# A change to a kernel

A Trainium2 kernel in raw Bass. Each change is traced through the code before it is run; then its result is given, and at the end why.

## The inputs

From the reference program:

~~~python
D_MODEL = 1024
BATCH = 1
SEQ = 512
DEPTH = 1
EPS = 1e-6
D_MIX = D_MODEL
RET_HEADS = 4
RET_DK = 128
RET_DV = 128
RET_WIDTH = RET_HEADS * RET_DV
RET_CHUNK = 128
RET_ROPE_THETA = 10000.0
DIFF_HEADS = 4
DIFF_DH = 64
DIFF_DV = 2 * DIFF_DH
DIFF_WIDTH = DIFF_HEADS * DIFF_DV
Q_BLOCK = 128
ROPE_THETA = 500000.0
ROT_DIM = DIFF_DH // 4
RET_Q = RET_HEADS * RET_DK
RET_K = RET_HEADS * RET_DK
RET_V = RET_HEADS * RET_DV
RET_G = RET_WIDTH
DIFF_Q = DIFF_HEADS * 2 * DIFF_DH
DIFF_K = DIFF_HEADS * 2 * DIFF_DH
DIFF_V = DIFF_HEADS * DIFF_DV
SPLITS = [RET_Q, RET_K, RET_V, RET_G, DIFF_Q, DIFF_K, DIFF_V]
D_IN_PROJ = sum(SPLITS)
N_EXPERTS = 32
TOP_K = 4
D_FF = D_MODEL
SWIGLU_LIMIT = 7.0
SWIGLU_ALPHA = 1.702
MOE_BLOCK = 128
kernel_name = "hybrid_retention_diffattn_moe_encoder"
~~~

The reference program's inputs, by name, type and shape:

~~~text
x: float32 [1, 512, 1024]
positions: int32 [1, 512]
norm1_w: float32 [1, 1024]
w_in: float32 [1, 1024, 3584]
ret_log_decay_fwd: float32 [1, 4]
ret_log_decay_bwd: float32 [1, 4]
ret_norm_w: float32 [1, 512]
q_norm_w: float32 [1, 64]
k_norm_w: float32 [1, 64]
lambda_q1: float32 [1, 64]
lambda_k1: float32 [1, 64]
lambda_q2: float32 [1, 64]
lambda_k2: float32 [1, 64]
diff_norm_w: float32 [1, 128]
w_out: float32 [1, 1024, 1024]
norm2_w: float32 [1, 1024]
w_router: float32 [1, 1024, 32]
b_router: float32 [1, 32]
w1: float32 [1, 32, 1024, 2048]
b1: float32 [1, 32, 2048]
w2: float32 [1, 32, 1024, 1024]
b2: float32 [1, 32, 1024]
~~~

## The kernel

This version passes the check below. Parts that the changes do not touch are left out, as marked.

~~~python
from contextlib import ExitStack
import concourse.bass as bass
from concourse import mybir
import numpy as np
P = 128
D = 1024
T = 512
NB = T // P
KD = D // P
HEADS = 4
DV = 128
DH = 64
ROT = DH // 4
NF8 = ROT // 2
NE = 32
TOPK = 4
W = 512
# ... lines 18 to 23 left out
CAP = 96
MAX_CHUNK = -(-T // CAP)
ASSIGNED = T * TOPK
MAX_OVER = 24
CHUNKS = 6
W1_COLS = [0, D, W, D + W]
ORDER = [0, 3, 5, 4, 1, 2]
FRONT_LOADS = [3, 3, 3, 0, 0, 0]
SLICES = 4
# ... lines 33 to 35 left out
for _n, _w in (("n1w", KD), ("n2w", KD), ("retw", HEADS), ("diffw", 1), ("invcol", 1), ("inv8", NF8), ("ldf", HEADS),
               ("ldb", HEADS), ("qw", DH), ("kw", DH), ("lam", 4 * DH), ("brt", NE)):
# ... lines 38 to 42 left out
C1 = 6.28125
C2 = float(np.float32(np.round((TWO_PI - C1) * 2**17) / 2**17))
C3 = float(np.float32(TWO_PI - C1 - C2))
MAGIC = 1.5 * 2.0**23
# ... lines 47 to 53 stand in the diff
        def sb(name, shape, dt=f32):
            return ctx.enter_context(nc.sbuf_tensor(name, shape, dt))
        def sem(name):
            return ctx.enter_context(nc.semaphore(name))
        ring = sb("ring", [P, RING, SLOT])
        X = sb("X", [P, NB, D])
        HT = sb("HT", [P, KD * T])
        hT = HT[:, :].rearrange("p (k t) -> p k t", k=KD)
# ... lines 62 to 69 stand in the diff
        small_used = [0]
        def tiny(*shape):
            n = int(np.prod(shape))
            a = small[:, small_used[0]:small_used[0] + n]
# ... lines 74 to 84 left out
        top8, topf, ev, gate4, esum = tiny(NB, 8), tiny(NB, 8), tiny(NB, TOPK), tiny(NB, TOPK), tiny(NB)
        idx8 = sb("idx8", [P, NB, 8], u32)
# ... lines 87 to 91 left out
        over_at = sb("over_at", [P, MAX_OVER + 1], i32)
        over_e = sb("over_e", [P, MAX_OVER], i32)
        place_idx, place_row = sb("place_idx", [P, 2], u32), sb("place_row", [P, 2], u32)
        arena = sb("arena", [P, 15872])
        def cut(at, n, *split):
            a = arena[:, at:at + n]
            if len(split) == 2:
                return a.rearrange("p (a b) -> p a b", a=split[0])
            if len(split) == 3:
                return a.rearrange("p (a b c) -> p a b c", a=split[0], b=split[1])
            return a
        def slots(s, n, parts):
            return ring[:, s:s + n, :].rearrange("p s c -> p (s c)").rearrange("p (a b) -> p a b", a=parts)
        NANG = T + NB * NF8
        rq, rk = cut(0, 2048, NB, W), cut(2048, 2048, NB, W)
        qrT, krT = cut(0, 2048, HEADS, T), cut(2048, 2048, HEADS, T)
        decay = cut(4096, HEADS * DIST, HEADS, DIST)
        h2T = cut(4096, 2048, 2, D)
        cosT, sinT = cut(7680, W), cut(8192, W)
        xs = cut(8704, 2048, 2, D)
        prob = cut(8704, 2048, 4, W)
        yrow = cut(8704, 2048, NB, W)
        ang, turns, red = cut(10752, NANG), cut(10752 + NANG, NANG), cut(10752 + 2 * NANG, 2 * NANG, 2, NANG)
        dist = cut(10752 + 4 * NANG, DIST)
        dtmp = cut(10752 + 4 * NANG + DIST, DIST)
        pos_sb = cut(4096, T + NB).bitcast(i32)
        ropet = cut(10752, 1024, 4, NB * 8 * NF8)
        amix = cut(10752, 1024, 2, W)
        std = cut(10752, 1024, 2, W)
        aT = cut(11776, 1024, 2, W)
        qsb = cut(12800, 1024, 2, W)
        roped = cut(13824, 1024, 2, W)
        sig = cut(12800, 2048)
        sqs = cut(14848, 1024)
        cs_row = sb("cs_row", [P, 2, NB * NF8])
        orow = slots(6, 1, NB)
        qdT = slots(7, 1, HEADS)
        kdT = slots(8, 1, HEADS)
        vd = slots(9, 1, NB)
        mixT = slots(8, 2, KD)
        vr = slots(10, 1, NB)
# ... lines 133 to 150 stand in the diff
        w_hi, w_lo = sb("w_hi", [P, SLICES, W], f32r), sb("w_lo", [P, SLICES, W], f32r)
        chosen = ring.rearrange("p s c -> p (s c)")[:, 0:NB * TOPK * D].rearrange("p (b k d) -> p b k d", b=NB, k=TOPK)
        ps = ctx.enter_context(nc.psum_tensor("ps", [P, 8, W], f32))
        x_in = [sem(f"x_in{b}") for b in range(NB)]
        par_in, pos_in, wr_in, b1_in, b2_in = sem("par_in"), sem("pos_in"), sem("wr_in"), sem("b1_in"), sem("b2_in")
        ring_in = [sem(f"ring_in{s}") for s in range(RING)]
        consts, consts0 = sem("consts"), sem("consts0")
        dve, act_own = sem("dve_chain"), sem("act_chain")
        sq_x, ms_x, sd_x, rs_x, xs_ready, xT_done, hT_ready = (sem(n) for n in (
            "sq_x", "ms_x", "sd_x", "rs_x", "xs_ready", "xT_done", "hT_ready"))
        red_ready, trig_ready, dexp_in, dexp_ready, lam_in, lam_exp = (sem(n) for n in (
            "red_ready", "trig_ready", "dexp_in", "dexp_ready", "lam_in", "lam_exp"))
        proj_done, proj_evac, sq_used, ms_q, sd_q, qk_ready = (sem(n) for n in (
            "proj_done", "proj_evac", "sq_used", "ms_q", "sd_q", "qk_ready"))
        qkT_done, qkT_evac, rot_done, rope_done = (sem(n) for n in ("qkT_done", "qkT_evac", "rot_done", "rope_done"))
        sc_done, max_ready, exp_done, comb_done, aT_done, aT_evac, av_done, o_evac, o_sq = (sem(n) for n in (
            "sc_done", "max_ready", "exp_done", "comb_done", "aT_done", "aT_evac", "av_done", "o_evac", "o_sq"))
        ms_o, sd_o, o_ready, mixT_done, mixT_ready = (sem(n) for n in ("ms_o", "sd_o", "o_ready", "mixT_done", "mixT_ready"))
        sig_g, st_done, std_ready, yv_done, y_evac, y_sq = (sem(n) for n in (
# ... lines 170 to 184 stand in the diff
             "hot_ready", "idx_done", "idx_ready", "hrT_done", "htE_ready", "up_done", "ub_ready", "glu_ready",
             "lin_ready", "gl_ready", "sg_ready", "act_ready", "acthi_ready", "actlo_ready", "whi_ready", "wlo_ready",
             "slice_used", "chunk_used", "y_ready", "sum_ready",
             "out_done"))
# ... lines 189 to 191 left out
        def bank(b, a=0, n=W):
            return ps[:, b, a:a + n]
        def wide(b):
            return ps[:, b:b + 2, :]
        def spread(ap, n):
            return ap.unsqueeze(len(ap.shape)).to_broadcast(list(ap.shape) + [n])
# ... lines 198 to 204 left out
        def pair(s):
            return ring[:, s:s + 2, :].rearrange("p s (k n) -> p (s k) n", n=W)
        def over_count(eng):
            return eng.value_load(over_at[0:1, MAX_OVER:MAX_OVER + 1], min_val=0, max_val=MAX_OVER)
        def further(eng, one_pass):
            eng.wait_ge(over_ready, 1)
            n_over = over_count(eng)
            with eng.If(n_over > 0):
                with eng.Fori(0, n_over) as j:
                    at = eng.value_load(over_at[0:1, bass.ds(j, 1)], min_val=0, max_val=MAX_CHUNK * NE - 1)
                    e = eng.value_load(over_e[0:1, bass.ds(j, 1)], min_val=0, max_val=NE - 1)
                    one_pass(j + NE, e, at)
        block = ctx.enter_context(nc.Block())
        @block.sync
        def _(sp):
            for b in range(NB):
                sp.dma_start(X[:, b, :], x_v[b]).then_inc(x_in[b], 16)
            for g, (_, c) in enumerate(GROUPS):
                if g >= 3:
                    sp.wait_ge(proj_done, 4 * (g - 2))
                sp.dma_start(pair(2 * (g % 3)), w_in_v[:, :, c:c + W]).then_inc(ring_in[2 * (g % 3)], 16)
            for n in range(2):
                sp.wait_ge(proj_done, 4 * (5 + n))
                sp.dma_start(pair(2 + 2 * n), w_out_v[:, :, n * W:(n + 1) * W]).then_inc(ring_in[2 + 2 * n], 16)
            def load(e, c):
                if c < 4:
                    src = w1_v[bass.ds(e, 1), :, :, W1_COLS[c]:W1_COLS[c] + W]
                else:
                    src = w2_v[bass.ds(e, 1), :, :, (c - 4) * W:(c - 3) * W]
                sp.dma_start(pair(2 * ORDER[c]), src.rearrange("a p k n -> p (a k) n")).then_inc(ring_in[2 * ORDER[c]], 16)
            for c in range(CHUNKS):
                s = ORDER[c]
                if c == 0:
                    sp.wait_ge(proj_done, 4 * 7)
                if s == 3:
                    sp.wait_ge(mixT_done, NB)
# ... lines 241 to 251 stand in the diff
                    if c in (0, 2):
                        sp.wait_ge(chunk_used, 2 * n + (c // 2 - 1))
                    elif c < 4:
                        sp.wait_ge(up_done, 4 * n + (c - 3))
                    else:
                        sp.wait_ge(wlo_ready, 2 * KD * n + KD * (c - 5))
                    load(e, c)
            with sp.Fori(1, NE) as n:
                weights(n, n)
# ... lines 261 to 268 stand in the diff
            sp.wait_ge(out_done, 16 * NB)
        @block.gpsimd
        def _(pool):
            nc.gpsimd.memset(ident[:, :], 0.0).then_inc(consts0, 1)
            nc.gpsimd.memset(before[:, :], 1.0).then_inc(consts0, 1)
            nc.gpsimd.memset(swap[:, :], 0.0).then_inc(consts0, 1)
            nc.gpsimd.memset(ones[:, :], 1.0).then_inc(consts0, 1)
            pool.wait_ge(consts0, 4)
            nc.gpsimd.affine_select(out=ident[:, :], in_=ident[:, :], compare_op=ALU.not_equal, fill=1.0, base=0,
                                    pattern=[[-1, P]], channel_multiplier=1).then_inc(consts, 1)
            nc.gpsimd.affine_select(out=before[:, :], in_=before[:, :], compare_op=ALU.is_gt, fill=0.0, base=0,
                                    pattern=[[1, P]], channel_multiplier=-1).then_inc(consts, 1)
# ... lines 281 to 283 left out
            nc.gpsimd.affine_select(out=swap[:, :], in_=swap[:, :], compare_op=ALU.not_equal, fill=1.0, base=DH,
                                    pattern=[[-1, P]], channel_multiplier=1).then_inc(consts, 1)
            nc.gpsimd.iota(iota_s[:, :], pattern=[[1, P]], base=0, channel_multiplier=0,
                           allow_small_or_imprecise_dtypes=True).then_inc(consts, 1)
            nc.gpsimd.iota(dist, pattern=[[1, DIST]], base=-(T - P), channel_multiplier=-1,
                           allow_small_or_imprecise_dtypes=True).then_inc(consts, 1)
            nc.gpsimd.iota(place_id, pattern=[[0, 1]], base=0, channel_multiplier=1,
# ... lines 291 to 296 stand in the diff
            def fetch(n, q):
                pool.wait_ge(idx_ready, n + 1)
                pool.sem_inc(fetches, 1)
                nc.gpsimd.indirect_dma_start(hrow[:, q, :], None, h2_rows,
                                             bass.IndirectOffsetOnAxis(ap=place_idx[0:CAP, q:q + 1], axis=0)
                                             ).then_inc(row_in[q], 16)
            def put(n, q):
                pool.wait_ge(y_ready, n + 1)
                pool.sem_inc(fetches, 1)
                nc.gpsimd.indirect_dma_start(y_rows, bass.IndirectOffsetOnAxis(ap=place_row[0:CAP, q:q + 1], axis=0),
                                             yrows, None).then_inc(y_stored[q], 16)
            pool.wait_ge(h2_stored, 16 * NB)
# ... lines 309 to 317 left out
            def over_pass(n, e, at):
# ... lines 319 to 326 left out
        def _(act):
            own = [0]
            def link(ins):
                own[0] += 1
                ins.then_inc(act_own, 1)
                act.wait_ge(act_own, own[0])
            act.dma_start(par_sb[:, :], par).then_inc(par_in, 16)
            act.dma_start(pos_sb, pos).then_inc(pos_in, 16)
            for b in range(NB):
                act.wait_ge(x_in[b], 16)
                nc.scalar.activation(sqs, X[:, b, :], ACT.Square, accum_out=ssx[:, b:b + 1]).then_inc(sq_x, 1)
# ... lines 338 to 343 left out
                nc.scalar.activation(xs[:, b % 2, :], X[:, b, :], ACT.Copy, scale=rsx[:, b:b + 1]).then_inc(xs_ready, 1)
            def evac(j):
# ... lines 346 to 349 left out
                if name in ("Qd", "Kd"):
# ... lines 351 to 353 left out
                    nc.scalar.activation(sqs[:, (j % 2) * W:(j % 2 + 1) * W], src, ACT.Square).then_inc(proj_evac, 1)
# ... lines 355 to 360 left out
                else:
                    dst = {"Vd": vd, "Vr": vr, "G": gg}[name]
                    nc.scalar.activation(dst[:, i, :], src, ACT.Copy).then_inc(proj_evac, 1)
# ... lines 364 to 367 left out
            nc.scalar.activation(cs_row[:, :, :], red[:, :, T:NANG], ACT.Sin).then_inc(trig_ready, 1)
# ... lines 369 to 384 left out
            def a_out(u):
# ... lines 386 to 388 left out
                nc.scalar.activation(aT[:, u % 2, :], bank(7), ACT.Copy).then_inc(aT_evac, 1)
            def o_out(i):
                act.wait_ge(av_done, HEADS * (i + 1))
# ... lines 392 to 394 left out
                nc.scalar.activation(sqs[:, 0:W], bank(2), ACT.Square).then_inc(o_evac, 1)
            for u in range(NB * HEADS):
                for s in range(2):
# ... lines 398 to 401 left out
                    nc.scalar.activation(prob[:, 2 * (u % 2) + s, :], bank(3 + 2 * (u % 2) + s), ACT.Exp,
# ... lines 403 to 408 left out
                if 1 <= u <= HEADS:
# ... lines 410 to 417 left out
            for i in range(NB):
                act.wait_ge(yv_done, NB * HEADS)
                if i == 0:
                    act.wait_ge(comb_done, NB * HEADS)
                nc.scalar.activation(yrow[:, i, :], bank(2 + i), ACT.Copy)
                if i >= 2:
                    act.wait_ge(y_sq, i - 1)
                nc.scalar.activation(sqs[:, (i % 2) * W:(i % 2 + 1) * W], bank(2 + i), ACT.Square).then_inc(y_evac, 1)
            act.wait_ge(ms_o, 2)
# ... lines 427 to 433 stand in the diff
                act.wait_ge(sq_x, NB + b + 1)
                act.wait_ge(ms_x, NB + b + 1)
# ... lines 436 to 442 stand in the diff
            nc.scalar.activation(ev, ev, ACT.Exp).then_inc(ev_ready, 1)
            def gate_sigmoid(n, t):
                act.wait_ge(glu_ready, 4 * n + (t + 1))
                nc.scalar.activation(sg[:, t % 2, :], ub[:, t % 2, 0:2 * CAP], ACT.Sigmoid, scale=ALPHA).then_inc(sg_ready, 1)
            def y_out(n, q, before):
                act.wait_ge(slice_used, 2 * KD * (n + 1))
                if before is not None:
                    act.wait_ge(y_stored[1 - q], before)
                nc.scalar.activation(yrows, ps[0:CAP, 4:6, :], ACT.Copy).then_inc(y_ready, 1)
            def act_high(n, t):
                act.wait_ge(act_ready, 4 * n + (t + 1))
                nc.scalar.activation(act_hi[:, 2 * t:2 * t + 2, :], actT[:, 2 * t:2 * t + 2, :], ACT.Copy
                                     ).then_inc(acthi_ready, 1)
            def w_high(n, j, first=False):
                s, k = divmod(j, KD)
                if k == 0:
                    act.wait_ge(ring_in[2 * ORDER[4 + s]], 16 * n + 16 * (FRONT_LOADS[ORDER[4 + s]] + 1))
                if j >= SLICES or not first:
                    act.wait_ge(slice_used, 2 * KD * n + (j + 1 - SLICES))
                nc.scalar.activation(w_hi[:, j % SLICES, :], pair(2 * ORDER[4 + s])[:, k, :], ACT.Copy).then_inc(whi_ready, 1)
            def one_pass(n, first=False):
# ... lines 464 to 466 left out
                        act_high(n, t - 1)
                for j in range(SLICES):
                    w_high(n, j, first)
# ... lines 470 to 484 stand in the diff
                one_pass(2 * i + 1)
                y_out(2 * i + 1, 1, 16 * i + 16)
                one_pass(2 * i + 2)
# ... lines 488 to 492 left out
        def _(v):
            own = [0]
            def link(ins):
                own[0] += 1
                ins.then_inc(dve, 1)
                v.wait_ge(dve, own[0])
            TS, TT, STT = nc.vector.tensor_scalar, nc.vector.tensor_tensor, nc.vector.scalar_tensor_tensor
            def norm_x(b, k):
                v.wait_ge(sq_x, k + 1)
                TS(msx[:, k:k + 1], ssx[:, k:k + 1], 1.0 / D, EPS, ALU.mult, ALU.add).then_inc(ms_x, 1)
                v.wait_ge(sd_x, k + 1)
                nc.vector.reciprocal(rsx[:, k:k + 1], msx[:, k:k + 1]).then_inc(rs_x, 1)
            def norm_T(b):
# ... lines 506 to 508 left out
                TT(hT[:, :, b * P:(b + 1) * P], wide(2 * b).rearrange("p s (k t) -> p (s k) t", t=P),
                   spread(pcols("n1w"), P), ALU.mult).then_inc(hT_ready, 1)
# ... lines 511 to 515 left out
            v.wait_ge(consts, 5)
# ... lines 517 to 521 left out
            for s, shift in enumerate((0.0, 0.25)):
# ... lines 523 to 530 left out
                ins = TS(r, r, PI_LOW, -PI_LOW, ALU.min, ALU.max)
                if s:
                    ins.then_inc(red_ready, 1)
# ... lines 534 to 539 left out
            nc.vector.reduce_sum(lamt, prod, AX.X).then_inc(lam_in, 1)
            def qk_sums(g):
                for i in range(NB):
                    j = 4 * g + i
                    v.wait_ge(proj_evac, j + 1)
                    nc.vector.reduce_sum(ssq[:, g, 8 * i:8 * i + 8],
                                         sqs[:, (j % 2) * W:(j % 2 + 1) * W].rearrange("p (a c) -> p a c", a=8),
                                         AX.X).then_inc(sq_used, 1)
                v.wait_ge(sq_used, 4 * g + 4)
                TS(msq[:, g, :], ssq[:, g, :], 1.0 / DH, EPS, ALU.mult, ALU.add).then_inc(ms_q, 1)
            def qk_rest(g):
# ... lines 551 to 553 left out
                for i in range(NB):
                    cell = r[:, i, :].rearrange("p (a c) -> p a c", a=8)
# ... lines 556 to 569 left out
                TT(x2, t[2], t[3], ALU.add).then_inc(qk_ready, 1)
# ... lines 571 to 594 left out
            def rope(r):
                q = r % 2
                dst = (qrT if r < 4 else krT)[:, r % 4, :]
# ... lines 598 to 603 left out
                TT(dst, roped[:, 0, :], roped[:, 1, :], ALU.add).then_inc(rope_done, 1)
                v.wait_ge(rope_done, r + 1)
            def o_sum(i):
                v.wait_ge(o_evac, i + 1)
                nc.vector.reduce_sum(sso[:, 0, 4 * i:4 * i + 4], sqs[:, 0:W].rearrange("p (h c) -> p h c", h=HEADS),
                                     AX.X).then_inc(o_sq, 1)
# ... lines 610 to 623 left out
            def finish_heads(k, rows, count, size):
                v.wait_ge(o_sq if k == 0 else y_sq, NB)
                TS(mso[:, k, :], sso[:, k, :], 1.0 / DV, EPS, ALU.mult, ALU.add).then_inc(ms_o, 1)
                v.wait_ge(sd_o, k + 1)
                link(nc.vector.reciprocal(rso[:, k, :], mso[:, k, :]))
                flat = rows.rearrange("p b (h c) -> p (b h) c", h=HEADS)
                return TT(flat, flat, spread(rso[:, k, :], DV), ALU.mult)
            finish_heads(0, orow, 16, DV).then_inc(o_ready, 1)
            v.wait_ge(dexp_ready, HEADS)
            for q in range(NB * HEADS):
                h, m = divmod(q, NB)
                v.wait_ge(st_done, q + 1)
                if q >= 2:
                    v.wait_ge(yv_done, q - 1)
                a = (T - P) - P * m
                TT(std[:, q % 2, :], bank((0, 1, 6, 7)[q % 4]), decay[:, h, a:a + T], ALU.mult).then_inc(std_ready, 1)
# ... lines 640 to 642 left out
            def mix_columns(k, i):
# ... lines 644 to 646 left out
                if k == 0:
                    TS(mixT[:, 4:8, i * P:(i + 1) * P], src, dw, None, ALU.mult).then_inc(mixT_ready, 1)
                else:
                    TT(mixT[:, 0:4, i * P:(i + 1) * P], src, spread(pcols("retw"), P), ALU.mult).then_inc(mixT_ready, 1)
            for i in range(NB):
                mix_columns(0, i)
            for i in range(NB):
                v.wait_ge(y_evac, i + 1)
                nc.vector.reduce_sum(sso[:, 1, 4 * i:4 * i + 4],
                                     sqs[:, (i % 2) * W:(i % 2 + 1) * W].rearrange("p (h c) -> p h c", h=HEADS),
                                     AX.X).then_inc(y_sq, 1)
# ... lines 658 to 661 left out
            def h2_T(b):
# ... lines 663 to 665 left out
                TT(h2T[:, b % 2, :].rearrange("p (k t) -> p k t", k=KD),
                   wide(4 + 2 * (b % 2)).rearrange("p s (k t) -> p (s k) t", t=P),
                   spread(pcols("n2w"), P), ALU.mult).then_inc(h2T_ready, 1)
            def choose(b):
                v.wait_ge(lg_done, b + 1)
                TT(logits[:, b, :], bank(b, 0, NE), pcols("brt"), ALU.add).then_inc(lg_ready, 1)
                v.wait_ge(lg_ready, b + 1)
                link(nc.vector.max(top8[:, b, :], logits[:, b, :]))
                link(nc.vector.max_index(idx8[:, b, :], top8[:, b, :], logits[:, b, :]))
            for b in range(NB):
                for s in range(2):
                    w = 2 * b + s
                    v.wait_ge(op_done, w + 1)
                    cell = X[:, b, s * W:(s + 1) * W]
                    TT(cell, bank(w % 4), cell, ALU.add).then_inc(res_ready, 1)
                norm_x(b, NB + b)
                if b >= 1:
                    h2_T(b - 1)
            h2_T(NB - 1)
            for b in range(NB):
                choose(b)
# ... lines 687 to 738 stand in the diff
                   ).then_inc(hot_ready, 1)
            def places(n, q, stored=None):
                v.wait_ge(idx_done, n + 1)
                if stored is not None:
                    v.wait_ge(y_stored[q], stored)
                nc.vector.tensor_copy(place_idx[0:CAP, q:q + 1], ps[0:CAP, 6, 0:1])
                at = ps[0:CAP, 6, 1:2]
                STT(vacant[0:CAP], at, 0.0, place_id[0:CAP], ALU.is_ge, ALU.mult).then_inc(vacant_ready, 1)
                v.wait_ge(vacant_ready, n + 1)
                STT(place_row[0:CAP, q:q + 1], at, float(ASSIGNED), vacant[0:CAP], ALU.add, ALU.add).then_inc(idx_ready, 1)
            def columns(n, q):
                v.wait_ge(hrT_done, n + 1)
                TT(htE[:, q, :].rearrange("p (k t) -> p k t", k=KD),
                   ps[:, 6:8, CAP:5 * CAP].rearrange("p s (k t) -> p s k t", t=CAP),
                   spread(pcols("n2w").rearrange("p (s k) -> p s k", s=2), CAP), ALU.mult).then_inc(htE_ready, 1)
            def swiglu(n, e, t, first=False):
                v.wait_ge(up_done, 4 * n + (t + 1))
                if t >= 2 or not first:
                    v.wait_ge(act_ready, 4 * n + (t - 1))
                TT(ub[:, t % 2, :].rearrange("p (m t) -> p m t", t=CAP), ps[:, t, 0:4 * CAP].rearrange("p (m t) -> p m t", t=CAP),
                   spread(b1_sb[:, bass.ds(e, 1), 4 * t:4 * t + 4].rearrange("p a m -> p (a m)"), CAP), ALU.add
                   ).then_inc(ub_ready, 1)
                glu, lin = ub[:, t % 2, 0:2 * CAP], ub[:, t % 2, 2 * CAP:4 * CAP]
                v.wait_ge(ub_ready, 4 * n + (t + 1))
                TS(glu, glu, LIMIT, None, ALU.min).then_inc(glu_ready, 1)
# ... lines 764 to 769 stand in the diff
                   sg[:, t % 2, :].rearrange("p (m t) -> p m t", t=CAP), ALU.mult).then_inc(act_ready, 1)
            def act_low(n, t):
                v.wait_ge(acthi_ready, 4 * n + (t + 1))
                TT(act_lo[:, 2 * t:2 * t + 2, :], actT[:, 2 * t:2 * t + 2, :], act_hi[:, 2 * t:2 * t + 2, :].bitcast(f32),
                   ALU.subtract).then_inc(actlo_ready, 1)
            def w_low(n, j):
                s, k = divmod(j, KD)
                v.wait_ge(whi_ready, 2 * KD * n + (j + 1))
                TT(w_lo[:, j % SLICES, :], pair(2 * ORDER[4 + s])[:, k, :], w_hi[:, j % SLICES, :].bitcast(f32),
# ... lines 779 to 784 stand in the diff
                for j in range(SLICES):
# ... lines 786 to 802 stand in the diff
                    w_low(n, j)
            v.wait_ge(b_in, 32)
# ... lines 805 to 810 stand in the diff
                link(STT(key, bank(1, NB * NE, NE), float(CAP * c), key, ALU.is_gt, ALU.mult))
            keys = over_key.rearrange("p c e -> p (c e)")
            for i in range(MAX_OVER // 8):
                top = over_top[:, 8 * i:8 * i + 8]
                link(nc.vector.max(top, keys))
                if i < MAX_OVER // 8 - 1:
                    link(nc.vector.match_replace(out=keys, in_to_replace=top, in_values=keys, imm_value=0.0))
            link(TS(over_some, over_top, 0.0, None, ALU.is_gt))
            link(nc.vector.reduce_sum(over_n, over_some, AX.X))
# ... lines 820 to 830 stand in the diff
                expert(2 * i + 2, 0, 16 * i + 16)
            expert(NE - 1, 1, last=True)
            def over_pass(n, e, at):
                v.wait_ge(idx_done, n)
# ... lines 835 to 850 stand in the diff
        @block.tensor
        def _(pe):
            MM, TR = nc.tensor.matmul, nc.tensor.transpose
            pe.wait_ge(consts, 5)
            def turn_x(b):
                pe.wait_ge(xs_ready, b + 1)
                for k in range(KD):
                    t = TR(bank(2 * b + k // 4, (k % 4) * P, P), xs[:, b % 2, k * P:(k + 1) * P], ident[:, :])
                t.then_inc(xT_done, 1)
            def project(j):
# ... lines 861 to 870 left out
                for k in range(KD):
# ... lines 872 to 875 left out
                    m = MM(bank(j % 2), lhs, rhs, start=k == 0, stop=k == KD - 1)
                m.then_inc(proj_done, 1)
            def rotate(r):
                pe.wait_ge(proj_evac, 20 + r + 1)
                MM(bank(r % 2), swap[:, :], qsb[:, r % 2, :], start=True, stop=True).then_inc(rot_done, 1)
# ... lines 881 to 894 left out
            def scores(u):
# ... lines 896 to 900 left out
                for s in range(2):
                    MM(bank(3 + 2 * (u % 2) + s), qdT[s * DH:(s + 1) * DH, h, i * P:(i + 1) * P],
                       kdT[s * DH:(s + 1) * DH, h, :], start=True, stop=True).then_inc(sc_done, 1)
            def turn(u):
# ... lines 905 to 907 left out
                for k in range(NB):
                    t = TR(bank(7, k * P, P), amix[:, u % 2, k * P:(k + 1) * P], ident[:, :])
                t.then_inc(aT_done, 1)
            def values(u):
                i, h = divmod(u, HEADS)
# ... lines 913 to 915 left out
                for k in range(NB):
                    m = MM(bank(2, h * DV, DV), aT[:, u % 2, k * P:(k + 1) * P], vd[:, k, h * DV:(h + 1) * DV],
                           start=k == 0, stop=k == NB - 1)
                m.then_inc(av_done, 1)
            for u in range(NB * HEADS):
# ... lines 921 to 923 left out
                    turn(u - 1)
                if u >= 2:
                    values(u - 2)
                if u >= 9:
# ... lines 928 to 935 stand in the diff
                    pe.wait_ge(rope_done, 8)
                    pe.wait_ge(exp_done, 32)
                    pe.wait_ge(aT_evac, 16)
                if q >= 4:
                    pe.wait_ge(std_ready, q - 3)
                MM(bank((0, 1, 6, 7)[q % 4]), krT[:, h, m * P:(m + 1) * P], qrT[:, h, :], start=True, stop=True
                   ).then_inc(st_done, 1)
            def ret_values(q):
# ... lines 944 to 947 left out
                for i in range(NB):
                    t = MM(bank(2 + i, h * DV, DV), std[:, q % 2, i * P:(i + 1) * P], vr[:, m, h * DV:(h + 1) * DV],
                           start=m == 0, stop=m == NB - 1)
                t.then_inc(yv_done, 1)
            ret_scores(0)
            ret_scores(1)
            for q in range(NB * HEADS):
                if q + 2 < NB * HEADS:
                    ret_scores(q + 2)
                ret_values(q)
            def turn_mix(k, rows):
                pe.wait_ge(o_ready, k + 1)
                for i in range(NB):
                    t = 4 * k + i
                    if t == 0:
                        pe.wait_ge(std_ready, NB * HEADS)
# ... lines 964 to 1017 left out
            pe.wait_ge(mask_ready, 1)
# ... lines 1019 to 1024 left out
            m.then_inc(rank_done, 1)
# ... lines 1026 to 1031 left out
            def turn_rows(n, q, k_th):
                pe.wait_ge(row_in[q], k_th)
                for k in range(KD):
                    m = TR(bank(6 + k // 4, (k % 4 + 1) * CAP, CAP), hrow[:, q, k * P:(k + 1) * P], ident[0:CAP, 0:CAP])
                m.then_inc(hrT_done, 1)
# ... lines 1037 to 1039 left out
            def up(n, q, r):
                t, j = divmod(r, 4)
                c = 2 * (t // 2) + j // 2
                if r % 8 == 0:
                    weights(n, c)
                    if r == 0:
                        pe.wait_ge(htE_ready, n + 1)
# ... lines 1047 to 1049 left out
                for k in range(KD):
                    m = MM(bank(t, j * CAP, CAP), pair(2 * ORDER[c])[:, k, col:col + P],
                           htE[:, q, k * CAP:(k + 1) * CAP], start=k == 0, stop=k == KD - 1)
# ... lines 1053 to 1056 left out
            def down(n):
                for j in range(2 * KD):
                    s, k = divmod(j, KD)
                    if s == 0 and k % 2 == 0:
                        pe.wait_ge(actlo_ready, 4 * n + (k // 2 + 1))
                    pe.wait_ge(wlo_ready, 2 * KD * n + (j + 1))
                    out, hi = ps[0:CAP, 4 + s, :], w_hi[:, j % SLICES, :]
                    MM(out, act_hi[:, k, :], hi, start=k == 0, stop=False)
                    MM(out, act_hi[:, k, :], w_lo[:, j % SLICES, :], start=False, stop=False)
                    MM(out, act_lo[:, k, :], hi, start=False, stop=k == KD - 1).then_inc(slice_used, 1)
            def expert(n, q, rows_next, first=False, last=False):
# ... lines 1068 to 1073 left out
                if not last:
                    turn_rows(n + 1, 1 - q, rows_next)
                for r in range(12, 16):
                    up(n, q, r)
                if not first:
# ... lines 1079 to 1099 stand in the diff
                expert(2 * i + 1, 1, 16 * i + 32)
                expert(2 * i + 2, 0, 16 * i + 32)
            expert(NE - 1, 1, None, last=True)
            def over_pass(n, e, at):
                index(n, e)
                turn_rows(n, 0, 16 * n + (16 - 16 * (NE // 2)))
# ... lines 1106 to 1110 left out
def kernel(x, positions, norm1_w, w_in, ret_log_decay_fwd, ret_log_decay_bwd, ret_norm_w,
           q_norm_w, k_norm_w, lambda_q1, lambda_k1, lambda_q2, lambda_k2, diff_norm_w,
           w_out, norm2_w, w_router, b_router, w1, b1, w2, b2):
    import concourse.bacc as bacc
    from concourse.bass_utils import run_bass_kernel_spmd as run
    def rows(a):
# ... lines 1117 to 1120 left out
    par = np.concatenate([
        np.asarray(norm1_w).reshape(KD, P).T, np.asarray(norm2_w).reshape(KD, P).T,
        np.asarray(ret_norm_w).reshape(HEADS, P).T, np.asarray(diff_norm_w).reshape(1, P).T,
        np.concatenate([inv_ret, inv_ret]).reshape(P, 1), rows(inv_diff),
        rows(ret_log_decay_fwd), rows(ret_log_decay_bwd), rows(q_norm_w), rows(k_norm_w),
        rows(lambda_q1), rows(lambda_k1), rows(lambda_q2), rows(lambda_k2), rows(b_router)], axis=1)
# ... lines 1127 to 1136 left out
    y_rows = nc.dram_tensor("y_rows", (ASSIGNED + CAP, D), mybir.dt.float32, kind="Internal").ap()
# ... lines 1138 to 1140 left out
~~~

## The check

Each version is built for the chip and then run in the instruction-level simulator with its race detector on. The run must end, and the outputs must be finite and agree with the reference within bounds. A version can fail by a data race, a semaphore race, a deadlock, NaN or inf, wrong values, a read of memory that it has not written, or a refusal by the build. The simulator fills memory that was never written with NaN and refuses most reads of bytes that still belong to an earlier tile.

## Change 1, to the kernel above

~~~diff
--- before.py
+++ after.py
@@ -47,7 +47,7 @@
 PI_LOW = 3.1415925
 def build_layer(nc, x, w_in, w_out, w_router, w1, b1t, w2, b2, par, pos, h2_rows, y_rows, out):
     f32, i32, u32 = mybir.dt.float32, mybir.dt.int32, mybir.dt.uint32
-    f32r = mybir.dt.float32r
+    f32r, bf16 = mybir.dt.float32r, mybir.dt.bfloat16
     ALU, ACT, AX = mybir.AluOpType, mybir.ActivationFunctionType, mybir.AxisListType
     ctx = ExitStack()
     with ctx:
@@ -62,8 +62,9 @@
         h2 = HT[:, :].rearrange("p (b d) -> p b d", b=NB)
         par_sb = sb("par_sb", [P, NPAR])
         ident = sb("ident", [P, P])
-        before = sb("before", [P, P])
-        ones = sb("ones", [P, P])
+        before = sb("before", [P, P], bf16)
+        ones = sb("ones", [P, P], bf16)
+        mask = sb("mask", [P, NB, NE], bf16)
         swap = sb("swap", [P, P])
         iota_s = sb("iota_s", [P, P])
         small = sb("small", [P, 592])
@@ -133,18 +134,20 @@
         gg = slots(11, 1, NB)
         posm = cut(0, MAX_CHUNK * NE * NB, MAX_CHUNK, NE, NB)
         b1_sb = cut(768, NE * 16, NE, 16)
-        gatesT = arena[0:NE, 1280:1280 + T]
-        logits, mask = cut(1792, NB * NE, NB, NE), cut(1920, NB * NE, NB, NE)
+        gatesT = arena[0:64, 1280:1280 + T]
+        logits, rank = cut(1792, NB * NE, NB, NE), cut(1920, NB * NE, NB, NE)
         eq, gts = cut(2048, NB * NE, NB, NE), cut(2176, NB * NE, NB, NE)
-        over_key = cut(2304, (MAX_CHUNK - 1) * NE, MAX_CHUNK - 1, NE)
+        over_key = cut(2816, (MAX_CHUNK - 1) * NE, MAX_CHUNK - 1, NE)
         ub, sg = cut(2304, 8 * CAP, 2, 4 * CAP), cut(3072, 4 * CAP, 2, 2 * CAP)
         actT = cut(3456, KD * CAP, KD, CAP)
-        b2_sb = arena[0:NE, 6144:6144 + D]
+        b2_sb = arena[0:64, 6144:6144 + D]
         wr_sb = cut(7168, KD * NE, KD, NE)
         htE = cut(7168, 2 * KD * CAP, 2, KD * CAP)
         onehot = cut(8704, NB * CAP, NB, CAP)
         tokens = cut(10112, NE * NB * 2, NE, NB, 2)
-        choice = cut(2304, NB * NE, NB, NE)
+        chose = cut(2304, TOPK * NB * NE, TOPK, NB * NE)
+        gated = cut(2816, TOPK * NB * NE, TOPK, NB * NE)
+        choice = eq
         yrows = arena[0:CAP, 9088:9088 + D]
         hrow = HT[0:CAP, 0:2 * D].rearrange("p (q d) -> p q d", q=2)
         act_hi, act_lo = sb("act_hi", [P, KD, CAP], f32r), sb("act_lo", [P, KD, CAP], f32r)
@@ -170,15 +173,16 @@
             "sig_g", "st_done", "std_ready", "yv_done", "y_evac", "y_sq"))
         op_done, res_ready, h2_ready, h2T_done, h2T_ready, lg_done, lg_ready = (sem(n) for n in (
             "op_done", "res_ready", "h2_ready", "h2T_done", "h2T_ready", "lg_done", "lg_ready"))
-        ev_in, ev_ready, mask_ready, rank_done, pos_ready, h2_stored = (sem(n) for n in (
-            "ev_in", "ev_ready", "mask_ready", "rank_done", "pos_ready", "h2_stored"))
+        ev_in, ev_ready, mask_ready, rank_done, h2_stored = (sem(n) for n in (
+            "ev_in", "ev_ready", "mask_ready", "rank_done", "h2_stored"))
         over_ready = sem("over_ready")
         b_in, fetches, tokens_ready = sem("b_in"), sem("fetches"), sem("tokens_ready")
         y_stored = [sem(f"y_stored{q}") for q in range(2)]
         gts_ready, gT_done, gT_ready, bias_done, bias_added = (sem(n) for n in (
             "gts_ready", "gT_done", "gT_ready", "bias_done", "bias_added"))
+        pads = sem("pads")
         all_stored, vacant_ready = sem("all_stored"), sem("vacant_ready")
-        chosen_in = [sem(f"chosen_in{b}") for b in range(NB)]
+        chosen_in = [[sem(f"chosen_in{b}_{k}") for k in range(TOPK)] for b in range(NB)]
         row_in = [sem(f"row_in{q}") for q in range(2)]
         (hot_ready, idx_done, idx_ready, hrT_done, htE_ready, up_done, ub_ready, glu_ready, lin_ready, gl_ready,
          sg_ready, act_ready, acthi_ready, actlo_ready, whi_ready, wlo_ready, slice_used, chunk_used, y_ready, sum_ready, out_done) = (sem(n) for n in (
@@ -241,11 +245,13 @@
                     sp.wait_ge(sc_done, 2 * NB * HEADS)
                 if s == 4:
                     sp.wait_ge(op_done, 2 * NB)
+                    sp.wait_ge(h2_stored, 16 * NB)
                 if s == 5:
                     sp.wait_ge(yv_done, NB * HEADS)
                     sp.wait_ge(o_ready, 2)
                 if s == 1:
                     sp.wait_ge(op_done, 2 * NB)
+                    sp.wait_ge(row_in[0], 16)
                 load(0, c)
             def weights(n, e):
                 for c in range(CHUNKS):
@@ -261,8 +267,9 @@
             further(sp, lambda n, e, at: weights(n, e))
             sp.wait_ge(all_stored, 1)
             for b in range(NB):
-                sp.dma_start(chosen[:, b, :, :], y_rows[b * P * TOPK:(b + 1) * P * TOPK, :].rearrange(
-                    "(p k) d -> p k d", k=TOPK)).then_inc(chosen_in[b], 16)
+                rows = y_rows[b * P * TOPK:(b + 1) * P * TOPK, :].rearrange("(p k) d -> p k d", k=TOPK)
+                for k in range(TOPK):
+                    sp.dma_start(chosen[:, b, k, :], rows[:, k, :]).then_inc(chosen_in[b][k], 16)
             for b in range(NB):
                 sp.wait_ge(sum_ready, TOPK * (b + 1))
                 sp.dma_start(out_v[b], X[:, b, :]).then_inc(out_done, 16)
@@ -291,6 +298,12 @@
                            allow_small_or_imprecise_dtypes=True).then_inc(consts, 1)
             nc.gpsimd.iota(token_row, pattern=[[TOPK * P, NB]], base=-ASSIGNED, channel_multiplier=TOPK,
                            allow_small_or_imprecise_dtypes=True).then_inc(consts, 1)
+            pool.wait_ge(yv_done, NB * HEADS)
+            pool.wait_ge(consts, 7)
+            nc.gpsimd.memset(arena[NE:64, 1280:1280 + T], 0.0).then_inc(pads, 1)
+            pool.wait_ge(pads, 1)
+            nc.gpsimd.memset(arena[NE:64, 6144:6144 + D], 0.0).then_inc(pads, 1)
+            pool.wait_ge(pads, 2)
             pool.wait_ge(mixT_done, 2 * NB)
             nc.gpsimd.iota(tokens[:, :, :, 0], pattern=[[0, NE], [P, NB]], base=0, channel_multiplier=1,
                            allow_small_or_imprecise_dtypes=True).then_inc(consts, 1)
@@ -427,7 +440,7 @@
             nc.scalar.activation(mso[:, 1, :], mso[:, 1, :], ACT.Sqrt).then_inc(sd_o, 1)
             act.dma_start(b1_sb, b1t.rearrange("p (e n) -> p e n", e=NE)).then_inc(b_in, 16)
             act.dma_start(wr_sb, w_router.rearrange("a (k p) e -> p (a k) e", p=P)).then_inc(wr_in, 16)
-            act.dma_start(b2_sb, b2.rearrange("a e d -> (a e) d")).then_inc(b_in, 16)
+            act.dma_start(b2_sb[0:NE], b2.rearrange("a e d -> (a e) d")).then_inc(b_in, 16)
             for b in range(NB):
                 act.wait_ge(res_ready, 2 * (b + 1))
                 nc.scalar.activation(sqs, X[:, b, :], ACT.Square, accum_out=ssx[:, NB + b:NB + b + 1]).then_inc(sq_x, 1)
@@ -436,7 +449,6 @@
                 nc.scalar.activation(msx[:, NB + b:NB + b + 1], msx[:, NB + b:NB + b + 1], ACT.Sqrt).then_inc(sd_x, 1)
                 act.wait_ge(rs_x, NB + b + 1)
                 nc.scalar.activation(h2[:, b, :], X[:, b, :], ACT.Copy, scale=rsx[:, NB + b:NB + b + 1]).then_inc(h2_ready, 1)
-            for b in range(NB):
                 act.wait_ge(h2_ready, b + 1)
                 act.dma_start(h2_v[b], h2[:, b, :]).then_inc(h2_stored, 16)
             act.wait_ge(ev_in, 1)
@@ -470,15 +482,16 @@
                 act_high(n, 2)
                 gate_sigmoid(n, 3)
                 w_high(n, SLICES)
+                w_high(n, SLICES + 1)
                 act_high(n, 3)
-                for j in range(SLICES + 1, 2 * KD):
+                for j in range(SLICES + 2, 2 * KD):
                     w_high(n, j)
             def over_pass(n, e, at):
                 one_pass(n)
                 act.wait_ge(y_stored[1], 8 * NE)
                 y_out(n, 1, 16 * n - 8 * NE)
             act.wait_ge(gT_done, 1)
-            nc.scalar.activation(gatesT, ps[0:NE, 2, :], ACT.Copy).then_inc(gT_ready, 1)
+            nc.scalar.activation(gatesT[0:NE], ps[0:NE, 2, :], ACT.Copy).then_inc(gT_ready, 1)
             one_pass(0, first=True)
             y_out(0, 0, None)
             with act.Fori(0, NE // 2 - 1) as i:
@@ -687,52 +700,39 @@
             link(TT(ev, top8[:, :, 0:TOPK], top8[:, :, 0:1].to_broadcast([P, NB, TOPK]), ALU.subtract))
             nc.vector.tensor_copy(topf, idx8[:, :, :]).then_inc(ev_in, 1)
             v.wait_ge(ev_in, 1)
-            iota_e = iota_s[:, 0:NE].unsqueeze(1).to_broadcast([P, NB, NE])
             for k in range(TOPK):
-                at = topf[:, :, k:k + 1].to_broadcast([P, NB, NE])
-                if k == 0:
-                    link(TT(mask, iota_e, at, ALU.is_equal))
-                else:
-                    link(TT(eq, iota_e, at, ALU.is_equal))
-                    if k == 1:
-                        link(nc.vector.tensor_copy(choice, eq))
-                    else:
-                        link(STT(choice, eq, float(k), choice, ALU.mult, ALU.add))
-                    ins = TT(mask, mask, eq, ALU.add)
-                    if k == TOPK - 1:
-                        ins.then_inc(mask_ready, 1)
-                    else:
-                        link(ins)
+                ins = TT(chose[:, k, :].rearrange("p (b e) -> p b e", b=NB),
+                         iota_s[:, 0:NE].unsqueeze(1).to_broadcast([P, NB, NE]),
+                         topf[:, :, k:k + 1].to_broadcast([P, NB, NE]), ALU.is_equal)
+            link(ins)
+            pairs = gated[:, 0:2, :]
+            link(TT(pairs, chose[:, 0:2, :], chose[:, 2:4, :], ALU.add))
+            TT(mask[:, :, :].rearrange("p b e -> p (b e)"), gated[:, 0, :], gated[:, 1, :], ALU.add).then_inc(mask_ready, 1)
+            v.wait_ge(mask_ready, 1)
+            flat = choice.rearrange("p b e -> p (b e)")
+            link(STT(flat, chose[:, 2, :], 2.0, chose[:, 1, :], ALU.mult, ALU.add))
+            link(STT(flat, chose[:, 3, :], 3.0, flat, ALU.mult, ALU.add))
             v.wait_ge(consts, 8)
             link(TT(tokens[:, :, :, 1], choice.rearrange("p b e -> p e b"), token_row.unsqueeze(1).to_broadcast([P, NE, NB]),
                     ALU.add))
             v.wait_ge(rank_done, 1)
-            link(TS(eq, bank(1, 0, NB * NE).rearrange("p (b e) -> p b e", b=NB), 1.0, None, ALU.add))
-            link(TT(eq, eq, mask, ALU.mult))
-            for c in range(MAX_CHUNK):
-                ins = TS(posm[:, c, :, :], eq.rearrange("p b e -> p e b"), -1.0 - CAP * c, None, ALU.add)
-                if c == MAX_CHUNK - 1:
-                    ins.then_inc(pos_ready, 1)
-                else:
-                    link(ins)
-            v.wait_ge(pos_ready, 1)
-            v.wait_ge(ev_ready, 1)
-            link(nc.vector.reduce_sum(esum, ev, AX.X))
-            link(nc.vector.reciprocal(esum, esum))
-            link(TT(gate4, ev, spread(esum, TOPK), ALU.mult))
-            def chose(k, out):
-                link(TT(out, iota_e, topf[:, :, k:k + 1].to_broadcast([P, NB, NE]), ALU.is_equal))
+            link(STT(rank, bank(1, 0, NB * NE).rearrange("p (b e) -> p b e", b=NB), 1.0, mask[:, :, :], ALU.add, ALU.mult))
+            def chunk_places(c):
+                return TS(posm[:, c, :, :], rank.rearrange("p b e -> p e b"), -1.0 - CAP * c, None, ALU.add)
+            link(chunk_places(0))
             def all_gates():
+                v.wait_ge(ev_ready, 1)
+                link(nc.vector.reduce_sum(esum, ev, AX.X))
+                link(nc.vector.reciprocal(esum, esum))
+                link(TT(gate4, ev, spread(esum, TOPK), ALU.mult))
                 for k in range(TOPK):
-                    dst = eq if k else gts
-                    chose(k, dst)
-                    link(TT(dst, dst, gate4[:, :, k:k + 1].to_broadcast([P, NB, NE]), ALU.mult))
-                    if k:
-                        ins = TT(gts, gts, eq, ALU.add)
-                        if k == TOPK - 1:
-                            ins.then_inc(gts_ready, 1)
-                        else:
-                            link(ins)
+                    ins = TT(gated[:, k, :].rearrange("p (b e) -> p b e", b=NB),
+                             chose[:, k, :].rearrange("p (b e) -> p b e", b=NB),
+                             gate4[:, :, k:k + 1].to_broadcast([P, NB, NE]), ALU.mult)
+                link(ins)
+                link(TT(pairs, gated[:, 0:2, :], gated[:, 2:4, :], ALU.add))
+                TT(gts.rearrange("p b e -> p (b e)"), gated[:, 0, :], gated[:, 1, :], ALU.add).then_inc(gts_ready, 1)
+                v.wait_ge(gts_ready, 1)
             def hot(n, at):
                 TT(onehot, iota_s[:, 0:CAP].unsqueeze(1).to_broadcast([P, NB, CAP]),
                    spread(posm.rearrange("p c e b -> p (c e) b")[:, bass.ds(at, 1), :].rearrange("p a b -> p (a b)"), CAP), ALU.is_equal
@@ -764,6 +764,8 @@
                 TS(lin, lin, LIMIT, -LIMIT, ALU.min, ALU.max).then_inc(lin_ready, 1)
                 v.wait_ge(lin_ready, 4 * n + (t + 1))
                 STT(lin, lin, 1.0, glu, ALU.add, ALU.mult).then_inc(gl_ready, 1)
+            def swiglu_end(n, t):
+                lin = ub[:, t % 2, 2 * CAP:4 * CAP]
                 v.wait_ge(gl_ready, 4 * n + (t + 1))
                 v.wait_ge(sg_ready, 4 * n + (t + 1))
                 TT(actT[:, 2 * t:2 * t + 2, :], lin.rearrange("p (m t) -> p m t", t=CAP),
@@ -779,6 +781,7 @@
                    ALU.subtract).then_inc(wlo_ready, 1)
             def later_half(n, e, first=False, next_rows=None):
                 swiglu(n, e, 2, first)
+                swiglu_end(n, 2)
                 act_low(n, 1)
                 if next_rows is not None:
                     columns(n + 1, next_rows)
@@ -786,17 +789,20 @@
                     w_low(n, j)
                 act_low(n, 2)
                 swiglu(n, e, 3, first)
-                for j in range(SLICES, SLICES + 2):
-                    w_low(n, j)
+                w_low(n, SLICES)
+                swiglu_end(n, 3)
+                w_low(n, SLICES + 1)
                 act_low(n, 3)
             def expert(n, q, stored=None, first=False, last=False):
                 if not last:
                     v.wait_ge(idx_done, n + 1)
                     hot(n + 1, n + 1)
                 swiglu(n, n, 0, first)
+                swiglu_end(n, 0)
                 if not last:
                     places(n + 1, 1 - q, stored)
                 swiglu(n, n, 1, first)
+                swiglu_end(n, 1)
                 act_low(n, 0)
                 later_half(n, n, first, None if last else 1 - q)
                 for j in range(SLICES + 2, 2 * KD):
@@ -805,6 +811,9 @@
             hot(0, 0)
             all_gates()
             places(0, 0)
+            for c in range(1, MAX_CHUNK):
+                ins = chunk_places(c)
+            link(ins)
             for c in range(1, MAX_CHUNK):
                 key = over_key[:, c - 1, :]
                 link(TS(key, iota_s[:, 0:NE], 1.0 + NE * c, None, ALU.add))
@@ -820,11 +829,11 @@
             link(nc.vector.tensor_copy(over_at[:, MAX_OVER:MAX_OVER + 1], over_n))
             link(TS(over_at[:, 0:MAX_OVER], over_top, -1.0, None, ALU.add))
             TS(over_e[:, :], over_at[:, 0:MAX_OVER], NE - 1, None, ALU.bitwise_and).then_inc(over_ready, 1)
-            columns(0, 0)
             for w in range(2 * NB):
                 v.wait_ge(bias_done, w + 1)
                 cell = X[:, w // 2, w % 2 * W:(w % 2 + 1) * W]
-                TT(cell, bank((6, 7, 2, 3)[w % 4]), cell, ALU.add).then_inc(bias_added, 1)
+                TT(cell, bank((3, 4, 5, 0)[w % 4]), cell, ALU.add).then_inc(bias_added, 1)
+            columns(0, 0)
             expert(0, 0, first=True)
             with v.Fori(0, NE // 2 - 1) as i:
                 expert(2 * i + 1, 1, 16 * i + 16)
@@ -835,16 +844,17 @@
                 hot(n, at)
                 places(n, 0, 16 * n - 8 * NE)
                 columns(n, 0)
-                swiglu(n, e, 0)
-                swiglu(n, e, 1)
+                for t in range(2):
+                    swiglu(n, e, t)
+                    swiglu_end(n, t)
                 act_low(n, 0)
                 later_half(n, e)
                 for j in range(SLICES + 2, 2 * KD):
                     w_low(n, j)
             further(v, over_pass)
             for b in range(NB):
-                v.wait_ge(chosen_in[b], 16)
                 for k in range(TOPK):
+                    v.wait_ge(chosen_in[b][k], 16)
                     STT(X[:, b, :], chosen[:, b, k, :], gate4[:, b, k:k + 1], X[:, b, :], ALU.mult, ALU.add
                         ).then_inc(sum_ready, 1)
                     v.wait_ge(sum_ready, TOPK * b + k + 1)
@@ -928,8 +938,8 @@
                     rotate(u - 9)
             turn(15)
             values(14)
+            rotate(7)
             values(15)
-            rotate(7)
             def ret_scores(q):
                 h, m = divmod(q, NB)
                 if q == 0:
@@ -1079,21 +1089,21 @@
                     pe.wait_ge(y_ready, n)
                 down(n)
             def gate_biases():
+                pe.wait_ge(pads, 2)
                 for w in range(2 * NB):
                     if w >= 4:
                         pe.wait_ge(bias_added, w - 3)
-                    MM(bank((6, 7, 2, 3)[w % 4]), gatesT[:, w // 2 * P:(w // 2 + 1) * P], b2_sb[:, w % 2 * W:(w % 2 + 1) * W],
+                    MM(bank((3, 4, 5, 0)[w % 4]), gatesT[:, w // 2 * P:(w // 2 + 1) * P], b2_sb[:, w % 2 * W:(w % 2 + 1) * W],
                        start=True, stop=True).then_inc(bias_done, 1)
             index(0, 0)
             pe.wait_ge(gts_ready, 1)
             for b in range(NB):
                 m = TR(ps[0:NE, 2, b * P:(b + 1) * P], gts[:, b, :], ident[:, :])
             m.then_inc(gT_done, 1)
-            turn_rows(0, 0, 16)
             pe.wait_ge(gT_ready, 1)
             pe.wait_ge(b_in, 32)
-            pe.wait_ge(htE_ready, 1)
             gate_biases()
+            turn_rows(0, 0, 16)
             pe.wait_ge(bias_added, 2 * NB)
             expert(0, 0, 16, first=True)
             with pe.Fori(0, NE // 2 - 1) as i:
~~~

### Trace

1. Hunks in order.
 - `bf16` is added. `before`, `ones` and a new `mask` tensor become bf16.
 - `gatesT` and `b2_sb` grow to 64 partitions. `rank`, `chose` and `gated` are new, `choice = eq`, and `over_key` moves to 2816.
 - `pos_ready` goes, `pads` comes, and `chosen_in` becomes 4x4.
 - Sync adds waits on `h2_stored` (slot pair 4) and `row_in[0]` (pair 1), and loads `chosen` per k.
 - Pool zeroes rows 32..63 of the two padded operands.
 - ACT stores h2 inside its loop, and `w_high(n, SLICES + 1)` moves ahead of `act_high(n, 3)`.
 - Vector gets a new routing sequence, a split `swiglu`, later chunk places, and `columns(0, 0)` after the bias sums.
 - PE moves `rotate(7)` before `values(15)`, puts the biases in banks 3, 4, 5, 0, and moves `turn_rows(0, 0, 16)` after them.

2. Types. `mask`, `before` and `ones` hold 0 and 1, exact in bf16, and the sums go to fp32 PSUM. The rank matmuls are in left-out lines; both named operands change together, so no mixed pair shows. `mask` is built by `TT(... gated[:, 0, :], gated[:, 1, :], ALU.add)`, a two-input add and not a reduction. Each token has distinct top experts, so its value stays 0 or 1. In bytes, two tensors lose 256 each per partition and `mask` adds 4*32*2 = 256; space shrinks.

3. Arena map. `posm` takes 6*32*4 = 768 words, 0..768. `b1_sb` ends at 1280, `gatesT` at 1792, `logits` at 1920, `rank` at 2048, `eq` at 2176, `gts` at 2304. Then `chose` is 2304..2816 and `gated` 2816..3328. `over_key` is 5*32 = 160 words, 2816..2976, inside `gated`. Is `gated` still live then? Its last read is the `gts` add, followed by `v.wait_ge(gts_ready, 1)`, before the first key. `ub` (2304..3072) and `sg` (3072..3456) are written from expert 0 on, after that. The older tenant `krT` (2048..4096) is read by the ret scores; Vector has passed `y_evac`, which ACT raises after `yv_done` 16.

4. Pads. The memsets cover arena rows 32..63 at 1280..1792 (once `qrT`) and 6144..7168 (where `decay` lay). The last `qrT` read is `ret_scores(15)`, ahead of `ret_values(15)` on PE, and matmuls complete in order, so `yv_done` 16 covers it. `decay` is read by the `std` products, whose `std_ready` should gate `ret_values`; that wait is in lines 944 to 947. `h2T` stops at 6144. Does anything else write those rows later? ACT fills `gatesT[0:NE]` and the DMA `b2_sb[0:NE]`, both rows 0..31. PE waits `pads` 2, `gT_ready` and `b_in` 32, so all 64 contraction rows are defined and the extra ones add 0*0. The `consts` wait of 7 matches the visible increments: `ident`, `before`, `swap`, `iota_s`, `dist`, `place_id`, `token_row`; `tokens` brings the 8 that Vector awaits.

5. Routing. The four `chose` products are independent, and `link(ins)` follows the last. Is the last increment enough for the first three? The Trainium skill's page on TensorE says that ScalarE and VectorE queues are strict FIFO, and the waited-on last instruction stands between them and the readers. `pairs` = (c0+c2, c1+c3), so `mask` is the sum of four; the wait on `mask_ready` precedes further reads. `choice` becomes c1 + 2*c2, then + 3*c3, equal to the old chain. `rank` = (psum + 1)*mask, one PSUM input and one SBUF input, both legal.

6. Places. `link(chunk_places(0))` supplies indices 0..31, all that `hot(0, 0)` and experts 1..31 need. Chunks 1..5 come before the overflow keys and are linked; `over_pass` reads them much later on the same engine. `gate4` is now formed in `all_gates` after `ev_ready`, before its first use.

7. Bias banks. For w=0..7 the banks are 3,4,5,0,3,4,5,0. Bank reuse at w=4 waits `bias_added` 1, at w=7 waits 4: the previous sum of that bank. Logits in banks 0 and 3 were read by `choose`, and 4, 5 by `h2_T`, all before `gts_ready`. Could PE meet Vector's key reads of bank 1? No bias uses bank 1, and `up` with t=1 starts after `bias_added` 8, later than the keys in Vector's order. The ACT read of bank 2 ends with `gT_ready`.

8. The removed `pe.wait_ge(htE_ready, 1)`. It guarded `columns(0, 0)`, which reads banks 6 and 7. `turn_rows(0, ...)` now follows the biases; its `row_in[0]` 16 follows `idx_ready` 1, so `places` has read bank 6. The next write there is index 1, which should wait on the hot vector that `hot(1, 1)` makes, and Vector issues that after `columns(0, 0)`. The wait itself is in left-out lines. `up` r=0 has its own `htE_ready` wait. Cycle check: the biases need ACT, pool and `b_in` only; Vector then waits `hrT_done` 1, which needs the fetch only. The chain runs through.

9. Sync waits. Loads go to pairs 0,3,5,4,1,2. `row_in[0]` 16 holds back c=4 and c=5, the w2 halves; the ups need c=0..3 only, and the fetch depends on no weight. Could the fetch for expert 2 raise `row_in[0]` beside the wait? It follows expert 0's `w_low`, which follows the held load. `h2_stored` is read only at its full 64, which suits the DMA rule that intermediate counts prove nothing.

10. Down pipeline, n=0. ACT: sigmoid 3, `w_high` 4 (`slice_used` 1), `w_high` 5 (`slice_used` 2), `act_high` 3. PE's j=0 and 1 need `actlo_ready` 1 and `wlo_ready` 2, supplied earlier by `act_low` 0 and `w_low` 0, 1. Vector: `swiglu` 3, `w_low` 4 (`whi_ready` 5), `swiglu_end` 3, `w_low` 5, `act_low` 3. `act_high` 3 waits `act_ready` 4, after `w_high` 4 only. No cycle appears; for n=15 every count shifts by 16 or 4, for n=31 likewise. `ub` reuse at t=3 waits `act_ready` 2, given by `swiglu_end` 1.

11. `rotate(7)` writes bank 1, `values(15)` bank 2. A deadlock would need ACT's projection evacuation 28 behind `o_out(3)`, which waits `av_done` 16. Lines 403 to 417 would settle that and are left out; nothing printed makes it so.

12. Result rows. Each of 16 `chosen` loads has its own semaphore and a wait of 16 before its STT. Semaphores grow by 12 to roughly 133 of the 256 on the core, of which some are reserved.

13. No printed fault stands. The riskiest new access is the 64-row bias matmul, closed by `pe.wait_ge(pads, 2)`; the leftover doubt is the `rotate(7)` order. A pass is forecast.

Verdict before the run: it passes the check (chance of passing: 82 in 100).

### Result

The version passed the check.

## Why change 1 passed

A near version failed with a data race:

~~~text
RaceCondition: Serialization hazard (Pool instruction with Q7 core 2 writing SBUF partitions 32-47 then Pool instruction with Q7 core 0 writing SBUF partitions 32-47): the earlier instruction is Pool instruction #17 and engine Pool is only synchronized with Pool instructions through #15 when the current instruction issues; two Q7 cores both reading, or both writing, the same 16 SBUF partitions at the same time can corrupt data and hang the Pool engine (seen on trn2 hardware). Make the Pool engine wait for the earlier instruction's completion before it issues the current one.
Earlier instruction:
[cut]
~~~

From that version to this one:

~~~diff
--- before.py
+++ after.py
@@ -300,6 +300,9 @@
                            allow_small_or_imprecise_dtypes=True).then_inc(consts, 1)
             pool.wait_ge(yv_done, NB * HEADS)
+            pool.wait_ge(consts, 7)
             nc.gpsimd.memset(arena[NE:64, 1280:1280 + T], 0.0).then_inc(pads, 1)
+            pool.wait_ge(pads, 1)
             nc.gpsimd.memset(arena[NE:64, 6144:6144 + D], 0.0).then_inc(pads, 1)
+            pool.wait_ge(pads, 2)
             pool.wait_ge(mixT_done, 2 * NB)
             nc.gpsimd.iota(tokens[:, :, :, 0], pattern=[[0, NE], [P, NB]], base=0, channel_multiplier=1,
~~~

It holds because Pool is made to finish before it changes the start partition of what it writes. The risk is `nc.gpsimd.memset(arena[NE:64, 1280:1280 + T], 0.0)`. Its operand starts at partition 32, and Q7 cores are counted from that start, so core 0 writes partitions 32-47. The iotas before it are counted from start 0, so their core 2 writes those partitions. The Trainium skill's GPSIMD page says that consecutive Pool instructions are no barrier between cores.

The near version lacked three waits. Its message names core 2 then core 0, both writing partitions 32-47, with Pool synchronized only through #15 while the earlier instruction is #17. That order fits a start-0 iota, likely `token_row`, followed by a memset, likely the first. `pool.wait_ge(consts, 7)` closes that pair; `yv_done` comes from PE, whose printed wait on Pool is `pe.wait_ge(consts, 5)`, so it does not cover the last two iotas, `place_id` and `token_row`.

The rule that two cores must not both write the same 16 partitions at once comes from the message; different columns do not help. By the same rule `pool.wait_ge(pads, 2)` keeps the later `tokens` iota, if its operand starts at 0, apart from the memsets. Each wait removed alone was not run. Both memsets start at partition 32, so `pads` 1 separates instructions with the same core map.

On a chip. No chip run of this version is shown, and a pass in the simulator leaves that open.

The trace in hindsight. The forecast was right, but the risk that the near version exposed was never tested. Step 4 treated `consts` 7 as a count that "matches the visible increments" and checked data, not which Q7 core writes which partitions; step 13 put the riskiest access in the bias matmul instead. Step 10 is false in "for n=15 every count shifts by 16 or 4": with `2 * KD * n` and `4 * n` the shifts are 240 and 60, and 496 and 124 for n=31. The conclusion about cycles is unaffected. Step 8 is false in "the biases need ACT, pool and `b_in` only": PE also waits for Vector's `gts_ready` before them and `bias_added` among them; Vector raises both before it waits `hrT_done` 1, so its conclusion stands too. The pass settles, for the simulator, the doubt of step 11 about `rotate(7)` and those on left-out lines in steps 2, 4 and 8.

To carry over. When a Pool memset or iota on a new start partition is added, count its Q7 cores from that start and check that Pool waits for the completion of neighbouring Pool instructions whose other cores write the same 16 partitions, even at other columns.
